# A change to a kernel

A Trainium2 kernel in Tile. Each change is traced through the code before it is run; then its result is given, and at the end why.

## The inputs

From the reference program:

~~~python
D_MODEL = 2048
BATCH = 1
SEQ = 256
DEPTH = 1
GRID_W = 64
WIN_H = 8
WIN_W = 16
Q_BLOCK = 128
HEAD_DIM = 128
NA_WIDTH = D_MODEL // 2
NA_HEADS = NA_WIDTH // HEAD_DIM
SSM_WIDTH = D_MODEL // 4
SSM_CH = 16
SSM_GROUPS = SSM_WIDTH // SSM_CH
SSM_STATE = 64
MEM_WIDTH = D_MODEL // 4
MEM_HEADS = 4
MEM_HEAD_DIM = MEM_WIDTH // MEM_HEADS
N_MEM = 256
MIX_WIDTH = NA_WIDTH + SSM_WIDTH + MEM_WIDTH
IN_WIDTH = 3 * NA_WIDTH + SSM_WIDTH + MEM_WIDTH
D_FF = 4 * D_MODEL
EPS = 1e-6
DT_MIN = 1e-3
DT_MAX = 1e-1
LAM_RE_MAX = -1e-4
kernel_name = "hybrid_natten_s5_memory_block"
_first_inputs = setup_inputs
_narrow_inputs = setup_inputs
~~~

The reference program's inputs, by name, type and shape:

~~~text
x: float32 [1, 256, 2048]
mem: float32 [1, 256, 2048]
norm_mix_pre: float32 [1, 2048]
w_in: float32 [1, 2048, 4096]
na_rpb: float32 [1, 8, 15, 31]
ssm_lam_re: float32 [1, 2, 32, 64]
ssm_lam_im: float32 [1, 2, 32, 64]
ssm_log_dt: float32 [1, 2, 32]
ssm_b_re: float32 [1, 2, 32, 64, 16]
ssm_b_im: float32 [1, 2, 32, 64, 16]
ssm_c_re: float32 [1, 2, 32, 16, 64]
ssm_c_im: float32 [1, 2, 32, 16, 64]
ssm_d: float32 [1, 32, 16]
w_glu: float32 [1, 512, 512]
b_glu: float32 [1, 512]
mem_norm: float32 [1, 2048]
w_mem_kv: float32 [1, 2048, 1024]
out_norm_na: float32 [1, 1024]
out_norm_ssm: float32 [1, 512]
out_norm_mem: float32 [1, 512]
w_out: float32 [1, 2048, 2048]
norm_mix_post: float32 [1, 2048]
norm_mlp_pre: float32 [1, 2048]
w_ff1: float32 [1, 2048, 8192]
w_ff2: float32 [1, 8192, 2048]
norm_mlp_post: float32 [1, 2048]
~~~

## The kernel

This version passes the check below. Parts that the changes do not touch are left out, as marked.

~~~python
import math
from contextlib import ExitStack
import numpy as np
import concourse.bass as bass
import concourse.tile as tile
from concourse import mybir
from concourse._compat import with_exitstack
from concourse.masks import make_identity
F32 = mybir.dt.float32
F32R = mybir.dt.float32r
I32 = mybir.dt.int32
AF = mybir.ActivationFunctionType
# ... lines 13 to 16 left out
D = 2048
KT = D // 128
# ... lines 19 to 23 left out
MEMH = 4
EPS = 1e-6
LAM_RE_MAX = -1e-4
SCALE = 128 ** -0.5
MASKED = -3.0e38
# ... lines 29 to 35 stand in the diff
    def k_outer(m, cols, rows=KT):
        for k in range(rows):
            p.extend((m, k, c) for c in cols)
    def out_outer(m, cols, ks):
# ... lines 40 to 46 stand in the diff
            out_outer("w_in", (h, 8 + h), range(KT))
    out_outer("w_out", range(16), range(12, 16))
    for o in range(0, 16, 2):
        if o == 2 * GLU_AT:
            out_outer("w_glu", range(4), range(4))
        out_outer("w_out", (o, o + 1), range(8))
    out_outer("w_out", range(16), range(8, 12))
    for h in range(2):
        b = HALF * h
        if h == 0:
            k_outer("w_ff1", range(b, b + G1))
            out_outer("w_ff1", range(b + G1, b + HALF), range(KT))
        else:
            out_outer("w_ff1", range(b, b + HALF), range(KT))
        for o in range(4):
            for k in range(b, b + HALF):
                p.extend(("w_ff2", k, c) for c in range(4 * o, 4 * o + 4))
# ... lines 64 to 73 left out
def hybrid_kernel(ctx: ExitStack, tc: tile.TileContext, A: dict, out: bass.AP, dbg=None):
    nc = tc.nc
    ctx.enter_context(tc.manual_schedule())
    mult, add, sub = ALU.mult, ALU.add, ALU.subtract
    V, G, ACT, PE = nc.vector, nc.gpsimd, nc.scalar, nc.tensor
    const = ctx.enter_context(tc.tile_pool(name="const", bufs=1))
    wpool = ctx.enter_context(tc.tile_pool(name="wpool", bufs=3))
    small = ctx.enter_context(tc.tile_pool(name="small", bufs=4))
# ... lines 82 to 88 left out
    def tt(eng, o, a, b, op):
        eng.tensor_tensor(o, a, b, op=op)
    def stt(o, a, s, b, op0, op1):
        V.scalar_tensor_tensor(o, a, s, b, op0=op0, op1=op1)
    def ts(o, a, s1, op0, s2=None, op1=None, eng=None):
        if op1 is None:
            (eng or V).tensor_scalar(o, a, s1, None, op0=op0)
        else:
            (eng or V).tensor_scalar(o, a, s1, s2, op0=op0, op1=op1)
    def act(o, i, f=AF.Copy, **kw):
        ACT.activation(o, i, f, **kw)
    def split(h, l, src, g):
        act(h, src, AF.Copy, scale=g)
        stt(l, src, g, h.bitcast(F32), mult, sub)
    vecs = const.tile([128, NV], F32, name="vecs")
    ACT.dma_start(vecs, A["vecs"])
    lam = const.tile([128, 3, 32], F32, name="lam")
    ACT.dma_start(lam, A["lam"])
    ident = const.tile([128, 128], F32, name="ident")
# ... lines 108 to 142 stand in the diff
        cur, pos = -1, CH
        nd = nv = 0
    def w_dma(upto):
        while W.nd <= min(upto, NCHUNK - 1):
            c = W.nd
            for f in before_dma.pop(c, ()):
                f()
            W.raw[c] = wpool.tile([128, CH * 128], F32, name="wraw", tag="wraw", bufs=3)
            nc.sync.dma_start(W.raw[c], wsrc[c])
            W.nd += 1
    def w_conv(upto):
        while W.nv <= min(upto, NCHUNK - 1):
            c = W.nv
            w_dma(c)
            for f in before_conv.pop(c, ()):
                f()
            h = wpool.tile([128, CH * 128], F32R, name="wh", tag="wh", bufs=3)
            l = wpool.tile([128, CH * 128], F32R, name="wl", tag="wl", bufs=3)
# ... lines 161 to 169 stand in the diff
    def take(n):
        if W.pos == CH:
            if W.cur >= 0:
                del W.con[W.cur]
            W.cur += 1
# ... lines 175 to 181 stand in the diff
        return h[:, a:b], l[:, a:b]
    def mm3(o, wh, wl, xh, xl, start, stop):
        PE.matmul(o, wh, xh, start=start, stop=False, skip_group_check=True)
        PE.matmul(o, wh, xl, start=False, stop=False, skip_group_check=True)
        PE.matmul(o, wl, xh, start=False, stop=stop, skip_group_check=True)
# ... lines 187 to 190 left out
    def rms(srcs, inv, name, bank=att, bcast=True):
        p = bank()
        for t in range(2):
            for i, s in enumerate(srcs):
                PE.matmul(p[:, t:t + 1], s[:, t * 128:(t + 1) * 128], ones[:, 0:1], start=(i == 0),
                          stop=(i == len(srcs) - 1), skip_group_check=True)
# ... lines 197 to 211 stand in the diff
            try:
# ... lines 213 to 226 stand in the diff
    a2 = A2.enter_context(tc.tile_pool(name="a2", bufs=1, side="right"))
    xH = a1.tile([128, KT, 256], F32R, name="xH", tag="x16", bufs=2)
    xL = a1.tile([128, KT, 256], F32R, name="xL", tag="x16", bufs=2)
    xst, mst = {}, {}
    sums = {}
    def stage_in(store, src, k0, k1):
        q = k0 // 4
        if q not in store:
            store[q] = a1.tile([128, 4, 256], F32, name="xst", tag="xst", bufs=2)
        nc.sync.dma_start(store[q][:, k0 - 4 * q:k1 - 4 * q, :], src[:, k0:k1, :])
    def sumsq(name, src, eng=None, **kw):
        if name not in sums:
            sums[name] = a1.tile([128, 256], F32, name="sum_" + name, tag="sums", bufs=3)
            act(sums[name], src, AF.Square, **kw)
            return
        q = a1.tile([128, 256], F32, name="sq", tag="sq", bufs=2)
        act(q, src, AF.Square, **kw)
        tt(G, sums[name], sums[name], q, add)
    def x_prep(k):
        src = xst[k // 4][:, k % 4, :]
        split(xH[:, k, :], xL[:, k, :], src, col(V_PRE, k))
        sumsq("x", src)
    memS = {}
    def m_prep(k):
        src = mst[k // 4][:, k % 4, :]
        m = a1.tile([128, 2, 256], F32R, name="memS", tag="asb", bufs=4)
        memS[k] = m
        split(m[:, 0, :], m[:, 1, :], src, col(V_MEM, k))
        sumsq("m", src)
    for k0, k1 in ((0, 1), (1, 2), (2, 4), (4, 8), (8, 12), (12, 16)):
        before_dma.setdefault(k0, []).append(lambda k0=k0, k1=k1: stage_in(xst, A["xT"], k0, k1))
    for k0 in range(0, 16, 4):
        before_dma.setdefault(14 + k0, []).append(lambda k0=k0: stage_in(mst, A["memT"], k0, k0 + 4))
    for k in range(KT):
        before_conv.setdefault(k, []).append(lambda k=k: x_prep(k))
        before_conv.setdefault(16 + k, []).append(lambda k=k: m_prep(k))
    n32 = [0]
    def t32(name):
        return const.tile([128, 32], F32, name=name)
    lr, th, r2, lbr, lbi, cfr, cfi = (t32(n) for n in ("lr", "th", "r2", "lbr", "lbi", "cfr", "cfi"))
    pw = const.tile([128, 7, 2, 32], F32, name="pw")
    def s32(name):
        return small.tile([128, 32], F32, name=name, tag=name, bufs=1)
    def exp32(o, x):
        t, n, r, p = s32("et"), s32("en"), s32("er"), s32("ep")
        ni = small.tile([128, 32], I32, name="eni", tag="eni", bufs=1)
        ts(t, x, -87.0, ALU.max, 88.0, ALU.min)
        ts(n, t, 1.4426950408889634, mult, 12582912.0, add)
        ts(n, n, -12582912.0, add)
        stt(r, n, -0.693359375, t, mult, add)
        stt(r, n, 2.12194440054690583e-4, r, mult, add)
        ts(p, r, 1.0 / 5040, mult)
        for c in (1.0 / 720, 1.0 / 120, 1.0 / 24, 1.0 / 6, 0.5, 1.0):
            stt(p, p, c, r, add, mult)
        ts(n, n, 127.0, add, 8388608.0, mult)
        V.tensor_copy(ni, n)
        stt(o, p, 1.0, ni.bitcast(F32), add, mult)
    def lam_task():
# ... lines 285 to 326 stand in the diff
        pc, psn = c, s
        for l in range(7):
            a, b = pw[:, l, 0, :], pw[:, l, 1, :]
            tt(V, t, psn, psn, mult)
# ... lines 331 to 338 stand in the diff
        tt(V, t, li, li, mult)
        tt(V, den, den, t, add)
        V.reciprocal(den, den)
        ts(r, lbr, -1.0, add)
        tt(V, a, r, lr, mult)
        tt(V, b, lbi, li, mult)
        tt(V, a, a, b, add)
        tt(V, cfr, a, den, mult)
        tt(V, a, lbi, lr, mult)
# ... lines 348 to 354 stand in the diff
    def load_b(ut):
        bpad[ut] = a2.tile([128, 2, 2, 4, 32], F32, name="bpad", tag="bpad", bufs=1)
        nc.sync.dma_start(bpad[ut], A["b"][:, ut])
    def load_c(ut):
# ... lines 359 to 364 stand in the diff
        load_b(ut)
        w = W1[ut] = a2.tile([128, 2, 2, 4, 64], F32, name="W1", tag="W1", bufs=1)
        b = bpad[ut]
        for d in range(2):
            ob = w[:, d, :, :, 32:64] if d == 0 else w[:, d, :, :, 0:32]
            ol = w[:, d, :, :, 0:32] if d == 0 else w[:, d, :, :, 32:64]
            t = a2.tile([128, 2, 4, 32], F32, name="pt", tag="pt", bufs=1)
            for (o, s, r_, i_) in ((ob, b[:, d], cfr, cfi), (ol, ob, lbr, lbi)):
                tt(V, t, s, bc4(i_, d, ut)[:, None].to_broadcast([128, 2, 4, 32]), mult)
# ... lines 374 to 380 stand in the diff
            for c in range(2):
                for h in range(2):
# ... lines 383 to 389 stand in the diff
        cc = CC[ut] = a2.tile([128, 2, 2, 2, 4, 32], F32, name="CC", tag="CC", bufs=1)
        for d in range(2):
            C, L = cc[:, d, 0], cc[:, d, 1]
            G.tensor_copy(C[:, 0], c[:, d, 0])
            ts(C[:, 1], c[:, d, 1], -1.0, mult, 0.0, add, eng=G)
            t = a2.tile([128, 2, 4, 32], F32, name="pt2", tag="pt2", bufs=1)
            tt(G, t, C, bc4(lbi, d, ut)[:, None].to_broadcast([128, 2, 4, 32]), mult)
# ... lines 397 to 403 stand in the diff
        p = att()
        w, cc = W1[ut], CC[ut]
        for d in range(2):
            for q in range(4):
                b = (32, 64) if d == 0 else (0, 32)
                for c in range(2):
                    PE.matmul(p[32 * q:32 * q + 32, d * 32:d * 32 + 32], w[:, d, c, q, b[0]:b[1]],
                              cc[:, d, 0, c, q, :], start=(c == 0), stop=(c == 1), skip_group_check=True,
                              tile_position=(0, 32 * q))
        for q in range(4):
            r = slice(32 * q, 32 * q + 32)
            act(BD[r, :, r], p[r, 0:64].rearrange("p (a b) -> p a b", a=2))
        stt(BD, ident[:, None, :].to_broadcast([128, 2, 128]), col(V_D, ut), BD, mult, add)
    def table(ut, d):
        T = TAB[ut, d] = a2.tile([128, 2, 4, 128], F32, name="tab", tag="tab", bufs=2)
        t = a2.tile([128, 2, 4, 64], F32, name="tabt", tag="tabt", bufs=1)
        G.memset(T[:, 0, :, 0:1], 1.0)
        G.memset(T[:, 1, :, 0:1], 0.0)
        for l in range(7):
            k = 1 << l
            def p(c):
                return pw[:, l, c, idx(ut, d)][:, None, :, None].to_broadcast([128, 2, 4, k])
            E, O = T[:, :, :, 0:k], T[:, :, :, k:2 * k]
            tt(G, t[:, :, :, 0:k], E, p(1), mult)
# ... lines 428 to 436 stand in the diff
        X = big()
        X5 = X.rearrange("p (h c s m) -> p h c s m", h=2, c=2, s=2)
        for c in range(2):
            for q in range(4):
                h = 64 * (q % 2)
                PE.matmul(X5[:, q % 2, c, q // 2, :], W1T[ut][h:h + 64, d, c, q // 2, :], U2[h:h + 64, 2 * ut + q // 2, :],
                          start=True, stop=True, skip_group_check=True)
        T = TAB[ut, d]
        AB = a2.tile([128, 2, 2, 512], F32, name="AB", tag="AB", bufs=2)
        a, b = AB[:, 0], AB[:, 1]
        a4 = a.rearrange("p c (q m) -> p c q m", q=4)
        b4 = b.rearrange("p c (q m) -> p c q m", q=4)
        for c in range(2):
            Xc = X5[:, :, c].rearrange("p h s m -> p s h m")
            tt(V, a4[:, c].rearrange("p (s h) m -> p s h m", s=2), Xc,
# ... lines 452 to 461 stand in the diff
                z = a[:, c, q * 128:(q + 1) * 128]
                if d:
# ... lines 464 to 483 stand in the diff
                      stop=False, skip_group_check=True)
        for i in range(2):
            for d in range(2):
                lam_c = (d == 0) == (i == 0)
# ... lines 488 to 491 left out
                                  CC[ut][:, d, 1 if lam_c else 0, c, q, :], HH[ut, d][:, c, q, h0:h0 + n],
                                  start=False, stop=(d == 1 and c == 1), skip_group_check=True,
                                  tile_position=(0, 32 * q))
        y = a2.tile([128, 256], F32, name="gy", tag="gy", bufs=1)
# ... lines 496 to 529 stand in the diff
        yHL["L"] = a2.tile([128, 4, 256], F32R, name="yL", tag="AB", bufs=2)
        half = const.tile([128, 1], F32, name="half")
# ... lines 532 to 540 stand in the diff
                      skip_group_check=True)
        P = a1.tile([128, 2, 256], F32, name="P", tag="asb", bufs=4)
        Pf = P.rearrange("p a b -> p (a b)")
        if bias is None:
            ts(Pf, p, -SCALE, mult)
        else:
            stt(Pf, p, -SCALE, bias.rearrange("p a b -> p (a b)"), mult, sub)
        mn = small.tile([128, 2], F32, name="mn", tag="mn")
        sm = small.tile([128, 2], F32, name="sm", tag="sm")
        V.tensor_reduce(mn, P, axis=AX.X, op=ALU.min)
        for t in range(2):
            act(P[:, t, :], P[:, t, :], AF.Exp, bias=mn[:, t:t + 1], scale=-1.0, accum_out=sm[:, t:t + 1])
# ... lines 553 to 559 stand in the diff
                PE.transpose(p[:, kt * 256 + t * 128:kt * 256 + (t + 1) * 128], P[:, t, kt * 128:(kt + 1) * 128],
# ... lines 561 to 567 stand in the diff
                      skip_group_check=True)
        if gcol is None:
            act(hl, p[:, 0:256])
# ... lines 571 to 582 stand in the diff
    def g0out(o):
# ... lines 584 to 601 stand in the diff
                s = uT[32 * q:32 * q + 32, :, i * 128:(i + 1) * 128]
                if i:
                    act(o, s)
# ... lines 605 to 635 stand in the diff
    memt = []
    def mem_task():
        rt, rb = st_rx["mt"], st_rx["mb"]
# ... lines 639 to 656 stand in the diff
        biasT[h] = a1.tile([128, 2, 256], F32, name="bias", tag="xst", bufs=2)
        nc.sync.dma_start(biasT[h], A["bias"][h])
    for g in range(2):
        pv2 = [acc(), acc()]
        for k in range(KT):
            wh, wl = take(4)
            for t in range(2):
                s = slice(t * 128, (t + 1) * 128)
                mm_tok(pv2[t], xH[:, k, s], xL[:, k, s], wh, wl, start=(k == 0), stop=(k == KT - 1))
        vt = a1.tile([128, 2, 512], F32, name="v", tag="v", bufs=2)
        for t in range(2):
            act(vt[:, t, :], pv2[t], AF.Copy, scale=rsX[:, t:t + 1])
        for h in range(4 * g, 4 * g + 4):
            load_bias(h)
            pp = acc()
            for j in range(2):
                for k in range(KT):
# ... lines 674 to 698 stand in the diff
        pp = acc()
        for j in range(2):
            for k in range(4):
                wh, wl = take(1)
                mm3(pp[:, j * 256:(j + 1) * 256], wh, wl, mixm[:, 0, k, :], mixm[:, 1, k, :], start=(k == 0),
                    stop=(k == 3))
        tt(V, acc1[:, o:o + 2, :], pp.rearrange("p (a b) -> p a b", a=2),
           st_rx["mo"][:, None, :].to_broadcast([128, 2, 256]), mult)
    drain(nf)
    mixs = {}
    def glu():
# ... lines 710 to 716 left out
        def fin():
            hb = const.tile([128, 4], F32, name="hb")
            ts(hb, vecs[:, V_BGLU:V_BGLU + 4], 0.5, mult)
            g4 = const.tile([128, 4], F32, name="g4")
            ts(g4, vecs[:, V_SSM:V_SSM + 4], 0.25, mult)
            for o in range(4):
                t = a2.tile([128, 256], F32, name="gt", tag="gt", bufs=1)
                act(t, pz[o // 2][:, (o % 2) * 256:(o % 2) * 256 + 256], AF.Tanh, bias=hb[:, o:o + 1], scale=0.5)
# ... lines 725 to 742 stand in the diff
            drain(st)
            gl = glu()
        pp = acc()
        for j in range(2):
            for k in range(8):
                wh, wl = take(1)
                mm3(pp[:, j * 256:(j + 1) * 256], wh, wl, mixn[:, 0, k, :], mixn[:, 1, k, :], start=(k == 0),
                    stop=(k == 7))
        t = a1.tile([128, 2, 256], F32, name="wt", tag="asb", bufs=4)
# ... lines 752 to 757 stand in the diff
        pp = acc()
        for j in range(2):
            for k in range(4):
                wh, wl = take(1)
# ... lines 762 to 767 left out
        else:
            q = a1.tile([128, 2, 256], F32, name="sq2", tag="asb", bufs=4)
            act(q, a, AF.Square)
            if o < 14:
                tt(G, s2, s2, q, add)
            else:
                last.append(q)
        for j in range(2):
            if o < 14:
                act(acc1[:, o + j, :], acc1[:, o + j, :], AF.Copy, scale=col(V_POST, o + j))
# ... lines 778 to 780 left out
    x1 = bp.tile([128, KT, 256], F32, name="x1")
    for k in range(0, KT, 4):
        nc.sync.dma_start(x1[:, k:k + 4, :], A["xT"][:, k:k + 4, :])
    hH = bp.tile([128, KT, 256], F32R, name="hH")
    hL = bp.tile([128, KT, 256], F32R, name="hL")
    q = last[0]
    r1, b1 = run(rms([s2[:, 0, :], s2[:, 1, :], q[:, 0, :], q[:, 1, :]], 1.0 / D, "r1"))
    for j in (14, 15):
        act(acc1[:, j, :], acc1[:, j, :], AF.Copy, scale=col(V_POST, j))
# ... lines 790 to 798 left out
    pg = [acc() for _ in range(4)] + [att(), att()] + [big()]
    def g1out(o):
        return (pg[o // 2] if o < 12 else pg[6])[:, (o % 2) * 256:(o % 2) * 256 + 256]
    for k in range(KT):
        if 0 < k < KT - 2:
            h_prep(k + 2)
        for o in range(G1):
            wh, wl = take(1)
            mm3(g1out(o), wh, wl, hH[:, k, :], hL[:, k, :], start=(k == 0 and o % 2 == 0), stop=(k == KT - 1))
# ... lines 808 to 815 left out
    def load_g3(o):
        g3t[o] = cp.tile([128, 512], F32, name="g3", tag="g3", bufs=2)
        nc.sync.dma_start(g3t[o], A["g3"][:, o * 512:(o + 1) * 512].to_broadcast([128, 512]))
    fs = small.tile([128, 2, 4], F32, name="fs", bufs=1)
    def f_evac(src, o):
# ... lines 821 to 823 left out
        tt(V, f, r, r, mult)
        act(pair2(fH, o), r, AF.Square)
        tt(V, pair2(fL, o), f, pair2(fH, o).bitcast(F32), sub)
    def g1_evac():
# ... lines 828 to 834 stand in the diff
            if k == 0:
                act(s3, x1[:, 0, :], AF.Square)
            else:
                q = cp.tile([128, 256], F32, name="sq3", tag="sq3", bufs=1)
                act(q, x1[:, k, :], AF.Square)
                tt(G, s3, s3, q, add)
            if k % 2 == 1:
                p = att()
                for t in range(2):
                    for j in range(2):
# ... lines 845 to 861 stand in the diff
                    wh, wl = take(1)
                    mm3(pp[:, j * 256:(j + 1) * 256], wh, wl, hH[:, k, :], hL[:, k, :], start=(k == 0),
                        stop=(k == KT - 1))
            f_evac(pp, o)
        if half == 0:
            drain(xt)
        for o in range(4):
# ... lines 869 to 877 left out
            for t in range(2):
                if half == 0:
                    act(facc[:, t, c], po[t])
                else:
# ... lines 882 to 884 left out
                    if o < 3:
                        tt(G, facc[:, t, c], facc[:, t, c], g3t[o][:, :], mult)
# ... lines 887 to 889 left out
    rt = st_rx["r2"]
    r22, r24, v, r = (small.tile([128, 2], F32, name=n, bufs=1) for n in ("r22", "r24", "fv", "fr2"))
    tt(V, r22, rt, rt, mult)
    tt(V, r24, r22, r22, mult)
# ... lines 894 to 900 stand in the diff
        tt(V, facc[:, t, c], facc[:, t, c], g3t[o][:, :], mult)
    for t in range(2):
        for o in range(4):
            c = slice(o * 512, (o + 1) * 512)
            stt(facc[:, t, c], facc[:, t, c], r[:, t:t + 1], x1t[:, t, c], mult, add)
# ... lines 906 to 911 left out
def arrange(inputs):
    I = {k: np.asarray(v) for k, v in inputs.items()}
    f = lambda n: I[n][0]
    def fmajor(a):
        return np.ascontiguousarray(a.T.reshape(KT, 128, a.shape[0]).transpose(1, 0, 2))
    def cols(v):
        return v.reshape(-1, 128).T
    A = {}
    A["w"] = stream({n: f(n) for n in ("w_in", "w_mem_kv", "w_glu", "w_out", "w_ff1", "w_ff2")})
    A["xT"] = fmajor(I["x"][0][PERM])
    A["memT"] = fmajor(I["mem"][0])
    A["vecs"] = np.ascontiguousarray(np.concatenate(
        [cols(f(n)) for n in ("norm_mix_pre", "mem_norm", "out_norm_na", "out_norm_ssm", "out_norm_mem",
                              "norm_mix_post", "norm_mlp_pre", "b_glu")] + [cols(f("ssm_d").reshape(-1))], axis=1))
# ... lines 926 to 953 left out
def kernel(**inputs):
    import concourse.bacc as bacc
    from concourse.bass_utils import run_bass_kernel_spmd
# ... lines 957 to 966 left out
~~~

## The check

Each version is built for the chip and then run in the instruction-level simulator with its race detector on. The run must end, and the outputs must be finite and agree with the reference within bounds. A version can fail by a data race, a semaphore race, a deadlock, NaN or inf, wrong values, a read of memory that it has not written, or a refusal by the build. The simulator fills memory that was never written with NaN and refuses most reads of bytes that still belong to an earlier tile. Tile gives a tile its slot at its first write; tiles of one tag take their slots in the order in which the code first writes them, while other ready work may be reordered; a deadlock over slots is found when the kernel is built. The race detector takes semaphore waits and drains, with what follows from them, as order. Queue order serves between TensorE's matmuls and transposes, except in the row-tile case below; on another engine it does not order a compute instruction's write after an earlier compute instruction's read, whatever the distance. It also counts as data races, when nothing orders them, two engines on one PSUM bank and 32-partition quadrant, reads included; two matmuls from different row tiles of one tiling mode into one bank and quadrant; and two Pool instructions in which different Q7 cores both read or both write the same 16 partitions, the cores being counted from each operand's start partition. A wait on an engine's compute instruction covers its earlier compute instructions. Most reads of SBUF or PSUM bytes last written under another tensor's name are refused, padding included.

## Change 1, to the kernel above

~~~diff
--- before.py
+++ after.py
@@ -29,7 +29,7 @@
 CH = 8
 G1 = 14
 HALF = DFF // 2 // 128
-GLU_AT = 5
+GLU_AT = 4
 V_PRE, V_MEM, V_NA, V_SSM, V_MO, V_POST, V_MLP, V_BGLU, V_D, NV = 0, 16, 32, 40, 44, 48, 64, 80, 84, 88
 def plan():
     p = []
@@ -40,7 +40,10 @@
         for c in cols:
             p.extend((m, k, c) for k in ks)
     k_outer("w_in", list(range(24, 28)) + list(range(28, 32)))
-    k_outer("w_mem_kv", range(8))
+    k_outer("w_mem_kv", range(8), KT - 2)
+    for cols in (range(4), range(4, 8)):
+        for k in range(KT - 2, KT):
+            p.extend(("w_mem_kv", k, c) for c in cols)
     for g in range(2):
         k_outer("w_in", range(16 + 4 * g, 20 + 4 * g))
         for h in range(4 * g, 4 * g + 4):
@@ -108,35 +111,48 @@
     make_identity(nc, ident)
     ones = const.tile([128, 2], F32, name="ones")
     G.memset(ones, 1.0)
-    mhalf = const.tile([128, 2], F32, name="mhalf")
-    G.memset(mhalf, -0.5)
     def col(base, i=0):
         return vecs[:, base + i:base + i + 1]
     tasks = []
-    credit = [0.0]
-    TICK = 2650.0
-    def spawn(gen, first=False):
-        tasks.insert(0, gen) if first else tasks.append(gen)
+    room = [0.0, 0.0]
+    TICK, CAP = 2600.0, 5000.0
+    def dv(n, k=1):
+        return k * (100 + 1.04 * n)
+    def pl(n, k=1):
+        return k * (130 + 2.25 * n)
+    def spawn(gen, pri=1):
+        i = sum(1 for t in tasks if t[0] <= pri)
+        tasks.insert(i, (pri, gen))
         return gen
-    def step(g):
+    def live(gen):
+        return any(t[1] is gen for t in tasks)
+    def step(gen):
         try:
-            credit[0] -= next(g) or 0.0
+            c = next(gen) or ()
+            d, p, e = (tuple(c) + (0, 0, 0))[:3]
+            room[0] += e - d
+            room[1] += e - p
         except StopIteration:
-            tasks.remove(g)
-    def tick(conv):
-        credit[0] = min(credit[0] + TICK - conv, 4000.0)
-        for g in list(tasks):
-            if credit[0] <= 0:
+            tasks[:] = [t for t in tasks if t[1] is not gen]
+    def tick(d, p):
+        room[0] = min(room[0] + TICK - d, CAP)
+        room[1] = min(room[1] + TICK - p, CAP)
+        for _, g in list(tasks):
+            if room[0] <= 0 or room[1] <= 0:
                 break
             step(g)
     def drain(g):
-        while g in tasks:
+        while live(g):
             step(g)
+    def wait_for(g):
+        while live(g):
+            yield ()
     wsrc = A["w"]
     NCHUNK = wsrc.shape[0]
     AHEAD, PREF = 2, 3
     before_dma, before_conv = {}, {}
-    on_pool = set(range(24, 104, 4))
+    pool_share = [False]
+    on_pool = {}
     class W:
         raw = {}
         con = {}
@@ -161,9 +177,10 @@
             r = W.raw.pop(c)
             n = CH * 128
             cuts = [0, 256, n] if c == 0 else [0, n]
+            on_pool[c] = pool_share[0] and room[1] > 2300.0 and room[0] < 3000.0
             for a, b in zip(cuts, cuts[1:]):
                 act(h[:, a:b], r[:, a:b])
-                tt(G if c in on_pool else V, l[:, a:b], r[:, a:b], h[:, a:b].bitcast(F32), sub)
+                tt(G if on_pool[c] else V, l[:, a:b], r[:, a:b], h[:, a:b].bitcast(F32), sub)
             W.con[c] = (h, l)
             W.nv += 1
             w_dma(c + PREF)
@@ -175,7 +192,7 @@
             W.pos = 0
             w_conv(W.cur + AHEAD)
             if W.cur > 0:
-                tick(0.0 if W.cur + AHEAD in on_pool else 1262.0)
+                tick(0.0 if on_pool.get(W.cur + AHEAD) else 1200.0, 2400.0 if on_pool.get(W.cur + AHEAD) else 0.0)
         h, l = W.con[W.cur]
         a, b = W.pos * 128, (W.pos + n) * 128
         W.pos += n
@@ -197,15 +214,17 @@
         v = small.tile([128, 2], F32, name="rv", tag="rv")
         ts(v, p[:, 0:2], inv, mult, EPS, add)
         r = const.tile([128, 2], F32, name="rs_" + name)
-        newton(r, v)
-        yield 1000
+        rsqrt(r, v)
+        yield 2200, 0, 400
         if not bcast:
             return r, None
+        yield ()
         b = const.tile([128, 256], F32, name="rb_" + name, tag="rb", bufs=4)
         for t in range(2):
             PE.matmul(p[:, 256 + t * 128:256 + (t + 1) * 128], r[:, t:t + 1].to_broadcast([128, 128]), ident,
                       start=True, stop=True, skip_group_check=True)
         act(b, p[:, 256:512])
+        yield 0, 0, 400
         return r, b
     def run(g):
         while True:
@@ -213,14 +232,17 @@
                 next(g)
             except StopIteration as e:
                 return e.value
-    def newton(r, v):
+    def rsqrt(r, v):
+        h = small.tile([128, 2], I32, name="rh", tag="rh")
         y = small.tile([128, 2], F32, name="ry", tag="ry")
         t = small.tile([128, 2], F32, name="rt", tag="rt")
-        tt(G, y, v, mhalf, ALU.pow)
-        tt(V, t, y, y, mult)
-        tt(V, t, t, v, mult)
-        ts(t, t, -0.5, mult, 1.5, add)
-        tt(V, r, y, t, mult)
+        ts(h, v.bitcast(I32), 1, ALU.logical_shift_right)
+        ts(y.bitcast(I32), h, -1.0, mult, 1597463007.0, add)
+        for i in range(4):
+            tt(V, t, y, y, mult)
+            tt(V, t, t, v, mult)
+            ts(t, t, -0.5, mult, 1.5, add)
+            tt(V, r if i == 3 else y, y, t, mult)
     A1 = ExitStack()
     A2 = ExitStack()
     a1 = A1.enter_context(tc.tile_pool(name="a1", bufs=1, side="left"))
@@ -285,42 +307,47 @@
         LR, LI, LD = lam[:, 0, :], lam[:, 1, :], lam[:, 2, :]
         dt, mag = s32("dt"), s32("mag")
         exp32(dt, LD)
-        yield 3500
+        yield 2500,
         ts(lr, LR, LAM_RE_MAX, ALU.min)
         tt(V, mag, lr, dt, mult)
         exp32(mag, mag)
-        yield 3500
+        yield 2800,
         tt(V, th, LI, dt, mult)
         k, r, y, sn, cs = s32("k"), s32("r"), s32("y"), s32("sn"), s32("cs")
-        ts(k, th, 1.0 / (2 * math.pi), mult, 12582912.0, add)
+        ts(k, th, 2 / math.pi, mult, 12582912.0, add)
         ts(k, k, -12582912.0, add)
-        stt(r, k, -6.28125, th, mult, add)
-        stt(r, k, -1.93500518798828125e-3, r, mult, add)
-        stt(r, k, -(2 * math.pi - 6.28125 - 1.93500518798828125e-3), r, mult, add)
-        ts(r, r, 0.5, mult)
+        stt(r, k, -1.5703125, th, mult, add)
+        stt(r, k, -4.837512969970703125e-4, r, mult, add)
+        stt(r, k, -(math.pi / 2 - 1.5703125 - 4.837512969970703125e-4), r, mult, add)
         tt(V, y, r, r, mult)
-        sc = [(-1.0) ** i / math.factorial(2 * i + 1) for i in range(7)]
-        cc = [(-1.0) ** i / math.factorial(2 * i) for i in range(8)]
-        ts(sn, y, sc[6], mult)
+        sc = [(-1.0) ** i / math.factorial(2 * i + 1) for i in range(6)]
+        cc = [(-1.0) ** i / math.factorial(2 * i) for i in range(7)]
+        ts(sn, y, sc[5], mult)
+        for i in range(4, 0, -1):
+            stt(sn, sn, sc[i], y, add, mult)
+        tt(V, sn, sn, r, mult)
+        tt(V, sn, sn, r, add)
+        ts(cs, y, cc[6], mult)
         for i in range(5, 0, -1):
-            stt(sn, sn, sc[i], y, add, mult)
-        stt(sn, sn, 1.0, r, add, mult)
-        ts(cs, y, cc[7], mult)
-        for i in range(6, 0, -1):
             stt(cs, cs, cc[i], y, add, mult)
         ts(cs, cs, 1.0, add)
-        yield 5000
-        tt(V, cs, cs, sn, mult)
-        ts(cs, cs, 2.0, mult)
-        tt(V, sn, sn, sn, mult)
-        ts(sn, sn, -2.0, mult, 1.0, add)
-        c, s, t = sn, cs, y
-        tt(V, k, c, c, mult)
-        tt(V, t, s, s, mult)
-        tt(V, k, k, t, add)
-        ts(k, k, -0.5, mult, 1.5, add)
-        tt(V, c, c, k, mult)
-        tt(V, s, s, k, mult)
+        yield 3500,
+        q, c, s, t = s32("q"), s32("c"), s32("s"), s32("t")
+        ts(q, k, 0.25, mult, 12582912.0, add)
+        ts(q, q, -12582912.0, add)
+        stt(k, q, -4.0, k, mult, add)
+        tt(V, q, k, k, mult)
+        ts(y, q, 1.0, ALU.is_equal)
+        tt(V, k, k, y, mult)
+        ts(y, q, 0.0, ALU.is_equal)
+        ts(q, q, 4.0, ALU.is_equal)
+        tt(V, y, y, q, sub)
+        tt(V, c, cs, y, mult)
+        tt(V, t, sn, k, mult)
+        tt(V, c, c, t, sub)
+        tt(V, s, sn, y, mult)
+        tt(V, t, cs, k, mult)
+        tt(V, s, s, t, add)
         tt(V, lbr, mag, c, mult)
         tt(V, lbi, mag, s, mult)
         tt(V, r2, mag, mag, mult)
@@ -331,8 +358,17 @@
             tt(V, a, pc, pc, mult)
             tt(V, a, a, t, sub)
             stt(b, pc, 2.0, psn, mult, mult)
+            if l == 0:
+                tt(V, k, a, a, mult)
+                tt(V, t, b, b, mult)
+                tt(V, k, k, t, add)
+                ts(k, k, -0.5, mult, 1.5, add)
+                tt(V, a, a, k, mult)
+                tt(V, b, b, k, mult)
             pc, psn = a, b
-        yield 9000
+            if l in (0, 3):
+                yield 3000,
+        yield 1600,
         den, a, b = k, s32("ca"), s32("cb")
         li = LI
         tt(V, den, lr, lr, mult)
@@ -348,7 +384,7 @@
         tt(V, b, r, li, mult)
         tt(V, a, a, b, sub)
         tt(V, cfi, a, den, mult)
-        yield 3000
+        yield 2200,
     def idx(ut, d):
         return slice(ut * 8 + d * 4, ut * 8 + d * 4 + 4)
     bpad, cpad = {}, {}
@@ -359,6 +395,7 @@
         cpad[ut] = a2.tile([128, 2, 2, 4, 32], F32, name="cpad", tag="cpad", bufs=1)
         nc.sync.dma_start(cpad[ut], A["c"][:, ut])
     W1, W1T, CC, TAB, HH = {}, {}, {}, {}, {}
+    TABOK = set()
     def bc4(x, d, ut):
         return x[:, idx(ut, d)][:, :, None].to_broadcast([128, 4, 32])
     def prep_b(ut):
@@ -374,7 +411,8 @@
                 tt(V, o, s, bc4(r_, d, ut)[:, None].to_broadcast([128, 2, 4, 32]), mult)
                 tt(V, o[:, 0], o[:, 0], t[:, 1], sub)
                 tt(V, o[:, 1], o[:, 1], t[:, 0], add)
-                yield 1500
+                yield 2 * dv(256) + 2 * dv(128),
+        yield ()
         wt = W1T[ut] = a2.tile([128, 2, 2, 2, 128], F32, name="W1T", tag="W1T", bufs=2)
         for d in range(2):
             p = att()
@@ -383,7 +421,7 @@
                     PE.transpose(p[:, (2 * c + h) * 128:(2 * c + h + 1) * 128],
                                  w[:, d, c, 2 * h:2 * h + 2, :].rearrange("p a b -> p (a b)"), ident)
             act(wt[:, d].rearrange("p a b c -> p (a b c)"), p)
-        yield 0
+            yield 0, 0, 440
     def prep_c(ut):
         load_c(ut)
         c = cpad[ut]
@@ -397,7 +435,7 @@
             tt(G, L, C, bc4(lbr, d, ut)[:, None].to_broadcast([128, 2, 4, 32]), mult)
             tt(G, L[:, 0], L[:, 0], t[:, 1], add)
             tt(G, L[:, 1], L[:, 1], t[:, 0], sub)
-            yield 0
+            yield 0, 1000 + 2 * pl(256) + 2 * pl(128)
     BD = const.tile([128, 2, 128], F32, name="BD")
     G.memset(BD, 0.0)
     def k0(ut):
@@ -428,9 +466,10 @@
             tt(G, O, E, p(0), mult)
             tt(G, O[:, 0], O[:, 0], t[:, 1, :, 0:k], sub)
             tt(G, O[:, 1], O[:, 1], t[:, 0, :, 0:k], add)
-            if l in (4, 5):
-                yield 0
-        yield 0
+            if l in (3, 4, 5):
+                yield 0, {3: 2800, 4: 1200, 5: 2200}[l]
+        yield 0, 4100
+        TABOK.add((ut, d))
     uT = a2.tile([128, 4, 256], F32, name="uT")
     U2 = a2.tile([128, 8, 128], F32, name="U2")
     def unit(ut, d):
@@ -452,10 +491,10 @@
                T[:, 0].rearrange("p (s h) m -> p s h m", s=2), mult)
             tt(V, b4[:, c].rearrange("p (s h) m -> p s h m", s=2), Xc,
                T[:, 1].rearrange("p (s h) m -> p s h m", s=2), mult)
-        yield 2500
+        yield dv(512, 4), 0, 1750
         tt(V, a[:, 0], a[:, 0], b[:, 1], add if d == 0 else sub)
         tt(V, a[:, 1], a[:, 1], b[:, 0], sub if d == 0 else add)
-        yield 1450
+        yield dv(512, 2),
         for q in range(4):
             i = ut * 8 + d * 4 + q
             for c in range(2):
@@ -464,20 +503,18 @@
                     z = z[:, ::-1]
                 V.tensor_tensor_scan(z, r2[:, i:i + 1].to_broadcast([128, 128]), z, 0.0, op0=mult, op1=add)
             if q == 1:
-                yield 1300
-        yield 1300
+                yield dv(130, 4),
+        yield dv(130, 4),
         Hd = HH[ut, d] = a2.tile([128, 2, 4, 128], F32, name="H", tag="H", bufs=2)
         tt(V, Hd, a4, T[:, 0][:, None].to_broadcast([128, 2, 4, 128]), mult)
         tt(G, b4, a4, T[:, 1][:, None].to_broadcast([128, 2, 4, 128]), mult)
-        yield 1262
+        yield dv(1024), pl(1024)
         tt(G, Hd[:, 0], Hd[:, 0], b4[:, 1], sub if d == 0 else add)
         tt(G, Hd[:, 1], Hd[:, 1], b4[:, 0], add if d == 0 else sub)
-        yield 0
+        yield 0, pl(512, 2)
     yg = a2.tile([128, 4, 256], F32, name="yg")
     yHL = {}
     def ssm_out(ut):
-        k0(ut)
-        yield 800
         p = att()
         for i in range(2):
             PE.matmul(p[:, i * 128:(i + 1) * 128], BD[:, i, :], uT[:, ut, i * 128:(i + 1) * 128], start=(i == 0),
@@ -496,34 +533,38 @@
         t = a2.tile([128, 256], F32, name="gt", tag="gt", bufs=1)
         act(y, p[:, 0:256])
         act(t, p[:, 0:256], AF.Square)
-        yield 0
+        yield 0, 0, 2500
         ts(t, t, 0.044715, mult, 1.0, add, eng=G)
         tt(G, t, t, y, mult)
         act(t, t, AF.Tanh, scale=math.sqrt(2.0 / math.pi))
-        yield 0
+        yield 0, pl(256, 2)
         stt(yg[:, ut, :], t, 1.0, y, add, mult)
         if dbg:
             dbg(f"y{ut}", y)
-        yield 550
+        yield dv(256),
     ssm_done = []
+    def tab_task():
+        for ut in range(4):
+            for d in range(2):
+                yield from table(ut, d)
     def ssm_task():
         yield from prep_b(0)
-        yield from table(0, 0)
         while not ssm_done:
-            yield 0
+            yield ()
         for ut in range(4):
             yield from prep_c(ut)
             for d in range(2):
-                n = ut * 2 + d + 1
-                tb = table(n // 2, n % 2) if n < 8 else iter(())
-                for c in unit(ut, d):
-                    next(tb, None)
-                    yield c
-                for _ in tb:
-                    yield 0
+                while (ut, d) not in TABOK:
+                    yield ()
+                yield from unit(ut, d)
+                if d == 0:
+                    k0(ut)
+                    yield 500, 0, 600
+            nx = prep_b(ut + 1) if ut < 3 else iter(((), ()))
+            for c in (next(nx), next(nx)):
+                yield c
             yield from ssm_out(ut)
-            if ut + 1 < 4:
-                yield from prep_b(ut + 1)
+            yield from nx
         yield from ssm_fin()
     def ssm_fin():
         yHL["H"] = a2.tile([128, 4, 256], F32R, name="yH", tag="AB", bufs=2)
@@ -532,9 +573,10 @@
         V.memset(half, 0.5)
         for ut in range(4):
             split(yHL["H"][:, ut, :], yHL["L"][:, ut, :], yg[:, ut, :], half)
-            yield 550
+            yield dv(256),
     def att_task(qk, vt, bias, hl, name, gcol):
         q, k = qk[:, 0, :], qk[:, 1, :]
+        yield ()
         p = att()
         for t in range(2):
             PE.matmul(p[:, t * 256:(t + 1) * 256], q[:, t * 128:(t + 1) * 128], k, start=True, stop=True,
@@ -553,7 +595,8 @@
         V.reciprocal(sm, sm)
         for t in range(2):
             ts(P[:, t, :], P[:, t, :], sm[:, t:t + 1], mult)
-        yield 2400
+        yield 2 * dv(512) + 700, 0, 860
+        yield ()
         p = att()
         for kt in range(2):
             for t in range(2):
@@ -561,7 +604,7 @@
                              ident)
         PT = a1.tile([128, 2, 256], F32, name="PT", tag="asb", bufs=4)
         act(PT.rearrange("p a b -> p (a b)"), p)
-        yield 0
+        yield 0, 0, 440
         p = att()
         for kt in range(2):
             PE.matmul(p[:, 0:256], vt[:, kt, :], PT[:, kt, :], start=(kt == 0), stop=(kt == 1),
@@ -571,12 +614,15 @@
         else:
             split(hl[0], hl[1], p[:, 0:256], gcol)
         sumsq(name, p[:, 0:256])
-        yield 550 if gcol is not None else 0
-    lt = spawn(lam_task())
-    st = spawn(ssm_task())
+        yield dv(256) if gcol is not None else 0, pl(256), 860
+    def first():
+        yield from lam_task()
+        spawn(tab_task(), 8)
+        yield from ssm_task()
+    st = spawn(first(), 9)
     st_rx = {}
     def rx_task():
-        yield 0
+        yield ()
         st_rx["t"], st_rx["b"] = yield from rms([sums["x"]], 1.0 / D, "x", acc)
     pu = big()
     pq = [att(), att()]
@@ -584,18 +630,19 @@
         return pu[:, o * 256:(o + 1) * 256] if o < 4 else pq[(o - 4) // 2][:, (o % 2) * 256:(o % 2) * 256 + 256]
     for k in range(KT):
         if k == 14:
-            rx = spawn(rx_task(), first=True)
+            rx = spawn(rx_task(), pri=1)
         for o in range(8):
             wh, wl = take(1)
             mm3(g0out(o), wh, wl, xH[:, k, :], xL[:, k, :], start=(k == 0 and o % 2 == 0), stop=(k == KT - 1))
-    qkm = [a1.tile([128, 2, 256], F32, name=f"qkm{h}", tag="qk", bufs=4) for h in range(MEMH)]
+    qkm = a1.tile([128, MEMH, 2, 256], F32, name="qkm")
     drain(rx)
     def g0_evac():
         b = st_rx["b"]
         tt(V, uT, pu.rearrange("p (a b) -> p a b", a=4), b[:, None, :].to_broadcast([128, 4, 256]), mult)
-        for h in range(MEMH):
-            tt(V, qkm[h][:, 0, :], pq[h // 2][:, (h % 2) * 256:(h % 2) * 256 + 256], b, mult)
-        yield 3300
+        for j in range(2):
+            tt(V, qkm[:, 2 * j:2 * j + 2, 0, :], pq[j].rearrange("p (a b) -> p a b", a=2),
+               b[:, None, :].to_broadcast([128, 2, 256]), mult)
+        yield dv(1024) + dv(512, 2),
         for q in range(4):
             for i in range(2):
                 o = U2[64 * (q % 2) + 32 * i:64 * (q % 2) + 32 * i + 32, q // 2:8:2, :]
@@ -605,31 +652,41 @@
                 else:
                     V.tensor_copy(o, s)
             if q == 1:
-                yield 800
+                yield dv(300, 2),
         ssm_done.append(1)
         if dbg:
             dbg("uT", uT.rearrange("p a b -> p (a b)"))
-        yield 800
-    ge = spawn(g0_evac(), first=True)
+        yield dv(300, 2),
+    ge = spawn(g0_evac(), pri=1)
     def rm_task():
-        yield 0
+        yield ()
         st_rx["mt"], st_rx["mb"] = yield from rms([sums["m"]], 1.0 / D, "m")
     pk = [acc(), acc()]
     pv = [acc(), acc()]
-    for k in range(KT):
-        if k == 14:
-            rm = spawn(rm_task(), first=True)
+    def mem_k(k):
         for o in range(4):
             wh, wl = take(1)
             m = memS[k]
             mm3(pk[o // 2][:, (o % 2) * 256:(o % 2) * 256 + 256], wh, wl, m[:, 0, :], m[:, 1, :],
                 start=(k == 0 and o % 2 == 0), stop=(k == KT - 1))
+    def mem_v(k):
         wh, wl = take(4)
+        m = memS[k]
         for t in range(2):
             s = slice(t * 128, (t + 1) * 128)
             mm_tok(pv[t], m[:, 0, s], m[:, 1, s], wh, wl, start=(k == 0), stop=(k == KT - 1))
+    for k in range(KT):
+        if k == 14:
+            rm = spawn(rm_task(), pri=1)
+        if k < KT - 2:
+            mem_k(k)
+            mem_v(k)
+    for f in (mem_k, mem_v):
+        for k in range(KT - 2, KT):
+            f(k)
     drain(ge)
     drain(rm)
+    pool_share[0] = True
     mixm = a1.tile([128, 2, MEMH, 256], F32R, name="mixm")
     yna = a1.tile([128, NAH, 256], F32, name="yna")
     rsX, rbX = st_rx["t"], st_rx["b"]
@@ -639,18 +696,16 @@
         vm = a1.tile([128, 2, 512], F32, name="v", tag="v", bufs=2)
         for t in range(2):
             act(vm[:, t, :], pv[t], AF.Copy, scale=rt[:, t:t + 1])
-        yield 1000
         for j in range(2):
-            for h in (2 * j, 2 * j + 1):
-                tt(V, qkm[h][:, 1, :], pk[j][:, (h % 2) * 256:(h % 2) * 256 + 256], rb, mult)
-        yield 1900
+            tt(V, qkm[:, 2 * j:2 * j + 2, 1, :], pk[j].rearrange("p (a b) -> p a b", a=2),
+               rb[:, None, :].to_broadcast([128, 2, 256]), mult)
+        yield dv(512, 2),
         for h in range(MEMH):
-            yield from att_task(qkm[h], vm[:, :, h * 128:(h + 1) * 128], None, (mixm[:, 0, h, :], mixm[:, 1, h, :]),
+            yield from att_task(qkm[:, h], vm[:, :, h * 128:(h + 1) * 128], None, (mixm[:, 0, h, :], mixm[:, 1, h, :]),
                                 "mo", col(V_MO, h))
         r, b = yield from rms([sums["mo"]], 1.0 / 512, "mo")
         st_rx["mo"] = b
-        yield 800
-    mt = spawn(mem_task(), first=True)
+    mt = spawn(mem_task(), pri=1)
     naT = []
     biasT = {}
     def load_bias(h):
@@ -674,25 +729,22 @@
                     wh, wl = take(1)
                     mm3(pp[:, j * 256:(j + 1) * 256], wh, wl, xH[:, k, :], xL[:, k, :], start=(k == 0),
                         stop=(k == KT - 1))
-            qk = a1.tile([128, 2, 256], F32, name="qk", tag="qk", bufs=4)
+            qk = a1.tile([128, 2, 256], F32, name="qk", tag="qk", bufs=2)
             tt(V, qk, pp.rearrange("p (a b) -> p a b", a=2), rbX[:, None, :].to_broadcast([128, 2, 256]), mult)
             hh = h % 4
             naT.append(spawn(att_task(qk, vt[:, :, hh * 128:(hh + 1) * 128], biasT[h], yna[:, h, :], "na", None),
-                             first=True))
+                             pri=1))
     drain(mt)
     acc1 = a1.tile([128, 16, 256], F32, name="acc1", tag="x16", bufs=2)
     mixn = a1.tile([128, 2, NAH, 256], F32R, name="mixn", tag="x16", bufs=2)
     def na_fin():
-        for t in naT:
-            while t in tasks:
-                yield 0
         for h in range(NAH):
+            yield from wait_for(naT[h])
             split(mixn[:, 0, h, :], mixn[:, 1, h, :], yna[:, h, :], col(V_NA, h))
-            yield 550
+            yield dv(256),
         r, b = yield from rms([sums["na"]], 1.0 / 1024, "na")
         st_rx["na"] = b
-        yield 800
-    nf = spawn(na_fin(), first=True)
+    nf = spawn(na_fin(), pri=1)
     def pair2(ap, o):
         return ap[:, o:o + 2, :].rearrange("p a b -> p (a b)")
     for o in range(0, 16, 2):
@@ -725,18 +777,18 @@
                 stt(yg[:, o, :], t, 1.0, yg[:, o, :], add, mult)
                 sumsq("s", yg[:, o, :], scale=0.25)
                 if o % 2:
-                    yield 1100
+                    yield dv(256, 2), pl(256, 2)
+            yield ()
             r, b = yield from rms([sums["s"]], 1.0 / 512, "s")
-            yield 800
             mixs["H"] = a2.tile([128, 4, 256], F32R, name="mixsH", tag="AB", bufs=2)
             mixs["L"] = a2.tile([128, 4, 256], F32R, name="mixsL", tag="AB", bufs=2)
             for o in range(4):
                 tt(V, yg[:, o, :], yg[:, o, :], b, mult)
                 split(mixs["H"][:, o, :], mixs["L"][:, o, :], yg[:, o, :], g4[:, o:o + 1])
-                yield 1100
+                yield dv(256, 2),
             if dbg:
                 dbg("ys", yg.rearrange("p a b -> p (a b)"))
-        return spawn(fin(), first=True)
+        return spawn(fin(), pri=1)
     gl = None
     for o in range(0, 16, 2):
         if o == 2 * GLU_AT:
@@ -752,6 +804,7 @@
         tt(V, t, pp.rearrange("p (a b) -> p a b", a=2), st_rx["na"][:, None, :].to_broadcast([128, 2, 256]), mult)
         tt(G, acc1[:, o:o + 2, :], acc1[:, o:o + 2, :], t, add)
     drain(gl)
+    pool_share[0] = False
     last = []
     s2 = a1.tile([128, 2, 256], F32, name="s2")
     for o in range(0, 16, 2):
@@ -828,7 +881,7 @@
         for o in range(0, G1, 2):
             src = pg[o // 2][:, 0:512]
             f_evac(src, o)
-            yield 1500
+            yield dv(512, 2),
     s3 = cp.tile([128, 256], F32, name="s3")
     def x1_task():
         for k in range(KT):
@@ -845,17 +898,16 @@
                         PE.transpose(p[:, t * 256 + j * 128:t * 256 + (j + 1) * 128],
                                      x1[:, k - 1 + j, t * 128:(t + 1) * 128], ident)
                 act(x1t[:, :, (k - 1) * 128:(k + 1) * 128], p.rearrange("p (t n) -> p t n", t=2))
-                yield 300
+                yield 0, pl(256, 2), 440
         rt, _ = yield from rms([s3], 1.0 / D, "r2", bcast=False)
         st_rx["r2"] = rt
-        yield 800
-    ge = spawn(g1_evac())
+    ge = spawn(g1_evac(), 2)
     for half in range(2):
         o0 = G1 if half == 0 else 0
         for o in range(o0, HALF, 2):
             if half == 0 and o == o0 + 4:
                 drain(ge)
-                xt = spawn(x1_task())
+                xt = spawn(x1_task(), 3)
             pp = acc()
             for j in range(2):
                 for k in range(KT):
@@ -894,7 +946,7 @@
     V.tensor_reduce(v, fs, axis=AX.X, op=add)
     tt(V, v, v, r24, mult)
     ts(v, v, 1.0 / D, mult, EPS, add)
-    newton(r, v)
+    rsqrt(r, v)
     tt(V, r, r, r22, mult)
     o, c = 3, slice(3 * 512, 4 * 512)
     for t in range(2):
~~~

### Trace

1. Diff in order.
 - `GLU_AT` goes from 5 to 4, and `plan` reorders the last two `w_mem_kv` rows into columns 0-3, then 4-7.
 - `mhalf` goes. The scheduler becomes `room` (DVE, Pool) with priorities. `on_pool` is now decided per chunk.
 - `newton` becomes `rsqrt`: integer seed, four iterations, new tag `rh` (I32).
 - `lam_task` gets quarter-turn reduction and new `s32` tiles `q`, `c`, `s`, `t`.
 - `tab_task` is split from `ssm_task` and joined by `TABOK`; tag `tab` stays at bufs=2.
 - `k0` moves between the units, and part of `prep_b(ut+1)` goes before `ssm_out(ut)`.
 - `qkm` becomes one tile `[128, MEMH, 2, 256]`; tag `qk` goes from 4 to 2 bufs.
 - The memory loop is split into `mem_k` and `mem_v`. `na_fin` waits head by head. Yields are re-costed.

2. Stream order. `k_outer("w_mem_kv", range(8), KT - 2)` gives rows 0..13 with columns 0..7. Then come k=14,15 columns 0-3, then k=14,15 columns 4-7. The consumer runs `mem_k(k)` (four `take(1)`) and `mem_v(k)` (one `take(4)`) for k<14, then `mem_k(14)`, `mem_k(15)`, `mem_v(14)`, `mem_v(15)`. The orders match. A `take(4)` starts at position 4 in the main loop and at 0 or 4 in the tail, so none crosses an 8-block chunk. `stop=(k == KT - 1)` still falls last in each group. `memS` has four asb slots; k=14 and 15 are held together while the next asb tile, `P`, comes later. With `GLU_AT` 4 both the plan and the consumer test `o == 2 * GLU_AT`, so they agree.

3. `rsqrt`. For v=1.0 the bits are 0x3F800000, shifted 0x1FC00000 = 532676608. The seed is 1597463007 - 532676608 = 1064786399, rounded to fp32 with an error of a few tens of units in the pattern, negligible. The output view is I32, so the value converts back to integer bits. `h` is written before it is read. Four Newton steps converge. No PSUM operand or Pool access is involved. The Trainium skill's page on DVE scalar operands says logical shifts are exact on the 32-bit lane, so this closes.

4. Quadrants. `k` is round(2·th/pi), then reduced by 4·round(k/4) into -2..2. For k=1: q=1, y=1, k·y=1; then y=(q==0)=0, q=(q==4)=0, y=0, giving c=-sn and s=cs. Correct. For k=2: q=4, k·0=0, y=0-1=-1, giving c=-cs and s=-sn. Correct. The names `k` and `t` are reused for the l=0 correction, and `den` takes `k` afterwards; both are written first.

5. PSUM operands. In `g0_evac`, `pq[j]` with `b` gives one PSUM input and one SBUF input. The `mem_task` form is the same with `pk[j]`. Output `qkm[:, 2j:2j+2, 0, :]` has shape [128,2,256], which matches. Slot 1 is written in `mem_task` before `att_task` reads it.

6. Table run-ahead. `tab_task` walks all eight `table(ut, d)` with no gate; `TABOK` only holds the reader back. Lam costs 18600 on DVE at about 1400 per tick, so the tables start near tick 15 and take about four ticks each. The third (1,0) starts near tick 23. `ssm_task` has priority 9, behind the tables at 8, and must finish `prep_b` (seven yields) and `prep_c` before `unit(0,0)`, near tick 24 or later. So `G.memset(T[:, 0, :, 0:1], 1.0)` for (1,0) can be traced before `tt(G, b4, a4, T[:, 1]...)` of `unit(0,0)`. It needs the slot of (0,0), whose last Pool reader is traced behind it. If `manual_schedule` keeps Pool in code order this is a cycle; if that ready work may go first, it is not. The printed lines do not settle it.

7. Space. `qkm` is 4·2·256·4 = 8192 bytes and tag `qk` is 2·2048 = 4096, against 8192 before. That is 4096 more; the sum is near the limit, so in bytes per partition:
 - a1: x16 32768, xst 8192, sums 3072, sq 2048, asb 8192, qkm 8192, qk 4096, v 8192, mixm 8192, yna 8192, s2 2048 = 93184.
 - a2: bpad 2048, cpad 2048, W1 4096, pt 1024, W1T 8192, CC 4096, pt2 1024, tab 8192, tabt 2048, uT 4096, U2 4096, AB 16384, H 8192, yg 4096, gy 1024, gt 1024 = 71680.
 - wpool: wraw, wh, wl, 3·4096 each = 36864.
 - const, padded to 32 bytes: vecs 352, lam 384, ident 512, ones 32, seven t32 896, pw 1792, seven rs 224, rb 4096, BD 1024, half, hb, g4 96 = 9408.
 - small: 18 `s32` and `eni` tiles 2304, rv/ry/rt/rh 512, mn/sm 256, fs 32, four finals 128 = 3232.
 The total is 214368 bytes.

8. Limit. The Trainium skill's SBUF page gives 224 KiB active less 16 KiB of DMA scratch, about 208 KiB = 212992 bytes. The new total is about 1,500 over. Without any padding it is about 213444, still over. The version before is 214368 - 4096 - 512 - 128 + 32 = 209664, which fits. Are a1 and a2 alive together? `s2` comes from a1 after `drain(gl)`, while `mixs` in a2 is still to be read by the `w_out` matmuls over rows 8..11, so yes. Unseen lines could only add tiles; a changed scratch size is not visible.

9. Remaining places. `nx = prep_b(ut + 1)` rewrites `W1` (bufs=1) after `k0(ut)` has been traced, so `W1[ut]`'s readers come earlier. `BD` is rewritten by `k0` after the previous `ssm_out` matmuls. `na_fin` waits on `naT[h]` before each split, and `mixn` reads come after `drain(nf)`.

10. Weighing. Arithmetic, stream order and operands hold. The space total exceeds the usable partition on every schedule, and the build meets it before any ordering. The table run-ahead into two `tab` slots is a second fault, a build-time deadlock, which would lead if the space were larger. The forecast is a refusal for lack of SBUF space, with deadlock as the runner-up.

Verdict before the run: the build refuses it (chance of passing: 14 in 100).

### Result

The version was refused by the build.

~~~text
ValueError: Not enough space for pool "a2" with 70 kb per partition, max_allocated=0 in MemoryType.SB. There was 68.5 kb per partition left
  Pool allocated at kernel.py:249
  line 1015, in kernel: hybrid_kernel(tc, A, out)
~~~

## Trying a fix

Steps 7 and 8 found it: pool "a2" asks 70 kb, step 7's 71680 bytes, and 68.5 kb remain beside "a1", `const`, `wpool` and `small`. Dead slots can supply the missing 1.5 kb: `s2` fits tag "qk"; `q`, `c`, `s`, `t` can take the finished `exp32` tags.

~~~diff
--- before.py
+++ after.py
@@ -144,5 +144,9 @@
     def drain(g):
         while live(g):
-            step(g)
+            for _, t in list(tasks):
+                step(t)
+                if t is g:
+                    break
+        room[:] = [max(r, 0.0) for r in room]
     def wait_for(g):
         while live(g):
@@ -220,4 +224,5 @@
             return r, None
         yield ()
+        p = bank()
         b = const.tile([128, 256], F32, name="rb_" + name, tag="rb", bufs=4)
         for t in range(2):
@@ -333,5 +338,5 @@
         ts(cs, cs, 1.0, add)
         yield 3500,
-        q, c, s, t = s32("q"), s32("c"), s32("s"), s32("t")
+        q, c, s, t = s32("et"), s32("en"), s32("er"), s32("ep")
         ts(q, k, 0.25, mult, 12582912.0, add)
         ts(q, q, -12582912.0, add)
@@ -547,4 +552,6 @@
         for ut in range(4):
             for d in range(2):
+                while ut and (ut - 1, d) not in HH:
+                    yield ()
                 yield from table(ut, d)
     def ssm_task():
@@ -807,5 +814,5 @@
     pool_share[0] = False
     last = []
-    s2 = a1.tile([128, 2, 256], F32, name="s2")
+    s2 = a1.tile([128, 2, 256], F32, name="s2", tag="qk", bufs=2)
     for o in range(0, 16, 2):
         pp = acc()
~~~

Reuse frees 2048 bytes in "a1" and 512 in `small`, more than 1.5 kb. Behind it, the `HH` gate stops tables overrunning two slots, `drain` steps the tasks ahead so a gated `st` cannot spin, and `rms` takes a fresh bank instead of holding one across yields. Remaining risks are PSUM or slot holds under the new task order, a later pool's space, and the untested `rsqrt` and quarter-turn arithmetic. Passing looks somewhat likelier than not. Chance of passing: 60 in 100.

The patched version passed the check.

The run confirms that the space now suffices: 2560 bytes come back against about 1.5 kb, so the patch cures the fault; it was not run on a chip. The `HH` gate, the new `drain` with its `room` reset and the second `bank()` passed only together with it, so none is proven needed. The gate gives up table run-ahead beyond two slots, and `drain` may trace other tasks earlier; quarter turns, `rsqrt` and `qkm` stay.

## Why change 1 failed

The deciding rule is in the Trainium skill's page on SBUF: 224 KiB active per partition less 16 KiB of DMA scratch, and every pool alive at once draws on the rest. Before the change, `qkm` and `qk` shared one tag of four slots, and the printed tiles left about 3,200 bytes spare. The change added 4704: 4096 for `qkm`, 512 for `s32` tiles, 128 for `rh`, less 32 for `mhalf`.

On a chip. The build refuses this version, so no program exists and nothing reaches a chip.

The trace in hindsight. The forecast before the first run was right. Steps 7 and 8 decided it and hold within the rounding and the unprinted lines.

Step 6's doubt, tables running ahead into two `tab` slots, is not settled: the build stopped earlier, and the patched version carries a gate, so the run-ahead was never run alone. It rests on estimated ticks and on scheduler behaviour that is not printed, so step 10 goes further than step 6 allows when it calls the run-ahead a second fault outright. In the patched version `while ut and (ut - 1, d) not in HH:` holds each table back until the unit two places earlier has traced its reads of `T`, since `HH[ut, d]` is set in the same step as those last reads. The pass also bears out step 3 on `rsqrt`; the patch left the arithmetic of `rsqrt` and the quadrants as it was, and only the tags of `q`, `c`, `s` and `t` changed.

To carry over. When a tile leaves a shared tag to become its own buffer, recount both: whatever the new tile takes beyond what the old tag's `bufs` give back is growth. Where the kernel already fills SBUF, add all pools that are alive together in bytes.
